# A change to a kernel

A Trainium2 kernel in Tile for eight cores. Each change is traced through the code before it is run; then its result is given, and at the end why.

## The inputs

From the reference program:

~~~python
D_MODEL = 2048
BATCH = 1
SEQ = 256
DEPTH = 1
GRID_W = 64
CTX_LEN = 256
MLA_HEADS = 8
Q_LORA = 512
KV_LORA = 256
NOPE_DIM = 128
ROPE_DIM = 64
V_DIM = 128
QK_DIM = NOPE_DIM + ROPE_DIM
ROPE_THETA = 10000.0
Q_BLOCK = 128
CHUNK = 128
SGU_GROUPS = 8
SGU_WIDTH = 1024
SGU_GROUP_DIM = SGU_WIDTH // SGU_GROUPS
D_FF = ((8 * D_MODEL // 3 + 255) // 256) * 256
N_BRANCH = 2
N_MOD = 6
EPS = 1e-6
OFF_KVC = Q_LORA
OFF_U = OFF_KVC + KV_LORA + ROPE_DIM
OFF_V = OFF_U + SGU_WIDTH
OFF_GATE = OFF_V + SGU_WIDTH
IN_COLS = OFF_GATE + N_BRANCH * D_MODEL
kernel_name = "hybrid_mla_sgu_prefix_dit_block"
_first_inputs = setup_float32
_narrow_inputs = setup_float32
~~~

The reference program's inputs, by name, type and shape, before any split over the cores:

~~~text
x: bfloat16 [1, 256, 2048]
c: bfloat16 [1, 2048]
ctx: bfloat16 [1, 256, 2048]
c_ctx: bfloat16 [2048]
w_mod: bfloat16 [1, 2048, 12288]
b_mod: bfloat16 [1, 12288]
norm1_g: bfloat16 [1, 2048]
w_in: bfloat16 [1, 2048, 6976]
q_norm_g: bfloat16 [1, 512]
kv_norm_g: bfloat16 [1, 256]
w_uq: bfloat16 [1, 512, 1536]
w_ukv: bfloat16 [1, 256, 2048]
qk_norm_q: bfloat16 [1, 192]
qk_norm_k: bfloat16 [1, 192]
sgu_norm_g: bfloat16 [1, 1024]
sgu_norm_b: bfloat16 [1, 1024]
w_spatial: bfloat16 [1, 8, 128, 128]
b_spatial: bfloat16 [1, 8, 128]
w_br_attn: bfloat16 [1, 1024, 2048]
w_br_sgu: bfloat16 [1, 1024, 2048]
w_out: bfloat16 [1, 2048, 2048]
norm2_g: bfloat16 [1, 2048]
w_ffn_in: bfloat16 [1, 2048, 11264]
w_ffn_out: bfloat16 [1, 5632, 2048]
~~~

## The kernel

This version passes the check below. Parts that the changes do not touch are left out, as marked.

~~~python
import contextlib
import ml_dtypes
import numpy as np
from concourse import bass, mybir
F32 = mybir.dt.float32
BF = mybir.dt.bfloat16
ALU = mybir.AluOpType
AF = mybir.ActivationFunctionType
AX = mybir.AxisListType
G8 = [list(range(8))]
EPS = 1e-6
WINDOW = 1100 * 1024
ALL = ("core_a", "core_b", "hbm")
def input_shard_spec():
    return {
        "x": (None, None, ALL),
        "ctx": (None, None, ALL),
        "w_uq": (None, None, ALL),
        "w_ukv": (None, None, ALL),
        "w_spatial": (None, ALL, None, None),
        "b_spatial": (None, ALL, None),
        "sgu_norm_g": (None, ALL),
        "sgu_norm_b": (None, ALL),
        "w_br_attn": (None, None, ALL),
        "w_br_sgu": (None, None, ALL),
        "w_out": (None, None, ALL),
        "norm1_g": (None, ALL),
        "norm2_g": (None, ALL),
        "w_ffn_out": (None, ALL, None),
    }
def _tables():
    n = np.arange(256)
    freqs = 10000.0 ** (-np.arange(16) / 16.0)
    row, col = n // 64, n % 64
    cos = np.zeros((64, 256))
    sin = np.zeros((64, 256))
    for base, pos in ((0, row), (32, col)):
        ang = freqs[:, None] * pos[None, :]
        cos[base:base + 16] = np.cos(ang)
        cos[base + 16:base + 32] = np.cos(ang)
        sin[base:base + 16] = -np.sin(ang)
        sin[base + 16:base + 32] = np.sin(ang)
    feat = np.concatenate([cos, sin])
    tok = np.stack([cos.T, sin.T], axis=1).reshape(2, 128, 128)
    rope = np.concatenate([feat, tok[0], tok[1]], axis=1)
    eye = np.eye(64)
    swap = np.zeros((64, 64))
    for d in range(64):
        b, o = d // 32 * 32, d % 32
        swap[b + (o + 16) % 32, d] = 1.0
    es = np.concatenate([eye, swap], axis=1)
    z = np.zeros((64, 128))
    half = np.repeat(np.eye(2), 64, axis=0)
    const = np.concatenate([np.eye(128), np.concatenate([es, z]), np.concatenate([z, es]), half], axis=1)
    return rope.astype(np.float32), const.astype(ml_dtypes.bfloat16)
def kernel(tc, ins, outs):
    nc = tc.nc
    out = outs[0]
    V, S, P, PE = nc.vector, nc.scalar, nc.gpsimd, nc.tensor
# ... lines 60 to 62 left out
    with contextlib.ExitStack() as es:
        es.enter_context(tc.manual_schedule())
        pool = es.enter_context(tc.sbuf_pool(name="sb", bufs=1))
        wp = es.enter_context(tc.sbuf_pool(name="wt", bufs=1))
        tp = es.enter_context(tc.sbuf_pool(name="tp", bufs=8))
        pm = es.enter_context(tc.psum_pool(name="pm", bufs=5))
        ps = es.enter_context(tc.psum_pool(name="ps", bufs=3))
        def sb(name, shape, dt=BF):
            return pool.tile(shape, dt, name=name)
        def wt(name, shape, offset):
            return wp.tile(shape, BF, name=name, offset=offset)
        cnt = [0]
        def tmp(shape, dt=BF):
            cnt[0] += 1
            return tp.tile(shape, dt, name=f"tmp{cnt[0]}", tag="tmp")
        def mmt(shape, dt=F32):
            cnt[0] += 1
            return pm.tile(shape, dt, name=f"mm{cnt[0]}", tag="mm")
        def smt(shape, dt=F32):
            cnt[0] += 1
            return ps.tile(shape, dt, name=f"sm{cnt[0]}", tag="sm")
        loads = []
        def load(dst, src, nbytes=131072, after=None):
            ins = nc.sync.dma_start(out=dst, in_=src)
            total = nbytes
            dep = mybir.DependencyInfo(mybir.DependencyClass.Sync, mybir.DependencyReason.DATA)
            for name, n in reversed(loads):
                total += n
                if total > WINDOW:
                    tc.add_manual_dep(ins.ins, name, dep, reason="load window")
                    break
            if after is not None:
                tc.add_manual_dep(ins.ins, after.ins.name, dep, reason="behind the exchange")
            loads.append((ins.ins.name, nbytes))
        warm_in = sb("warm_in", [128, 512])
        V.memset(warm_in[:], 0.0)
        def warm(n):
            pw_ = smt([128, 512])
            for _ in range(n):
                PE.matmul(pw_[:], lhsT=warm_in[:, 0:128], rhs=warm_in[:], start=True, stop=True)
        RA, RB, RC, RD = 0, 16384, 45056, 69632
        ss_all = sb("ss_all", [128, 8, 4], F32)
        lrecv = sb("lrecv", [128, 8, 288])
        lat_all = sb("lat_all", [128, 8, 288])
        hx_all = sb("hx_all", [128, 8, 512])
        vs_all = sb("vs_all", [128, 8, 4], F32)
        oT_all = sb("oT_all", [128, 8, 256])
        sT_all = sb("sT_all", [128, 8, 256])
        m_all = sb("m_all", [128, 2, 8, 256])
        y_all = sb("y_all", [128, 2, 8, 264])
        y2_all = sb("y2_all", [128, 8, 1], F32)
        fr = m_all
        fin = hx_all
        vecs = sb("vecs", [25, 128])
        P.memset(vecs[:], 0.0)
        wm_v = ins["w_mod"][0].rearrange("(p j) (i n) -> p j i n", j=16, i=6)
        cT = sb("cT", [128, 2, 16])
        xs = sb("xs", [128, 2, 256])
        cs = sb("cs", [128, 2, 256])
        const = sb("const", [128, 386])
        ident = const[:, 0:128]
        rope = sb("rope", [128, 512], F32)
        gkr = sb("gkr", [128, 64])
        pid = nc.sync.partition_id()
        S.dma_start(out=xs[:], in_=ins["x"][0].rearrange("(t p) f -> p t f", p=128))
        S.dma_start(out=cs[:], in_=ins["ctx"][0].rearrange("(t p) f -> p t f", p=128))
        S.dma_start(out=cT[:, 0, :], in_=ins["c"][0].rearrange("(p j) -> p j", p=128))
        S.dma_start(out=cT[:, 1, :], in_=ins["c_ctx"].rearrange("(p j) -> p j", p=128))
        P.dma_start(out=const[:], in_=const_d[:, :])
        for r0, n, w, src in (
            (0, 2, 128, ins["norm1_g"][0].rearrange("(r n) -> r n", n=128)),
            (2, 2, 128, ins["norm2_g"][0].rearrange("(r n) -> r n", n=128)),
            (4, 4, 128, ins["q_norm_g"][0].rearrange("(r n) -> r n", n=128)),
            (8, 2, 128, ins["kv_norm_g"][0].rearrange("(r n) -> r n", n=128)),
            (10, 1, 128, ins["qk_norm_q"][0:1, 0:128]),
            (11, 1, 128, ins["qk_norm_k"][0:1, 0:128]),
            (12, 1, 64, ins["qk_norm_q"][0:1, 128:192]),
        ):
            P.dma_start(out=vecs[r0:r0 + n, 0:w], in_=src)
        wm1 = wt("wm1", [128, 16, 2, 256], RA)
        j0 = 0
        for nj in (4, 4, 4, 2, 2):
            for i in range(2):
                load(wm1[:, j0:j0 + nj, i, :], wm_v[:, j0:j0 + nj, i, bass.ds(pid * 256, 256)], 65536 * nj)
            j0 += nj
            if j0 == 8:
                load(vecs[13:25, :],
                     ins["b_mod"][0].rearrange("(i n) -> i n", i=6)[:, bass.ds(pid * 256, 256)]
                     .rearrange("i (b n) -> i b n", n=128), 6144)
        wl = wt("wl", [128, 2, 832], RB + 24576)
        for j in range(2):
            load(wl[:, j, :], ins["w_in"][0, bass.ds(pid * 256 + 128 * j, 128), 0:832], 212992)
        win = wt("win", [128, 16, 768], RB)
        win_v = ins["w_in"][0].rearrange("(j p) n -> p j n", p=128)
        def load_win(c0, n, base, step, jn, after=None, qs=(0, 1, 2, 3)):
            for q in qs:
                load(win[:, q * jn:(q + 1) * jn, c0:c0 + n],
                     win_v[:, q * jn:(q + 1) * jn, bass.ds(pid * step + base, n)], 262144, after)
        wuq = sb("wuq", [128, 4, 192])
        wukv = sb("wukv", [128, 2, 256])
        load(wuq[:], ins["w_uq"][0].rearrange("(j p) n -> p j n", p=128), 393216)
        load(wukv[:], ins["w_ukv"][0].rearrange("(j p) n -> p j n", p=128))
        load(rope[:], rope_d[:, :], 262144)
        load(gkr[:], ins["qk_norm_k"][0:1, 128:192].broadcast_to([128, 64]), 32768)
        load_win(128, 128, 1856, 128, 4)
        load_win(0, 128, 832, 128, 4, None, (0, 1))
        wsp = sb("wsp", [128, 128])
        bsp = sb("bsp", [1, 128])
        gsg = sb("gsg", [128, 2, 128])
        ones = sb("ones", [128, 128])
        V.memset(ones[:], 1.0)
        ones32 = sb("ones32", [128, 128], F32)
        V.memset(ones32[:], 1.0)
        mhalf = sb("mhalf", [128, 4], F32)
        V.memset(mhalf[:], -0.5)
        def rsqrt_small(dst, src, n):
            P.tensor_tensor(dst, src, mhalf[:, 0:n], op=ALU.pow)
        with tc.collective(
            replica_groups=G8, sems=18,
            shared_outs=[t[:] for t in (ss_all, lrecv, lat_all, hx_all, vs_all, oT_all, sT_all, m_all, y_all, y2_all)],
        ) as cc:
            sems = list(cc.sems)
            def allgather(dst, src, pattern="R p f -> S p R f"):
                sem = sems.pop(0)
                inc = cc.remote_dma_broadcast_einops(dst, src, remote_sem=sem, repeat=pattern)
                trig = cc.last_trigger
                cc.wait_inc(sem, inc, acquire=[dst])
                return trig
            def alltoall(dst, src):
                sem = sems.pop(0)
                inc = cc.remote_dma_broadcast_einops(dst, src, remote_sem=sem, rearrange="R p S f -> S p R f")
                cc.wait_inc(sem, inc, acquire=[dst])
            ss = sb("ss", [128, 4], F32)
            for t in range(2):
                S.activation(tmp([128, 256])[:], xs[:, t, :], AF.Square, accum_out=ss[:, t:t + 1])
                S.activation(tmp([128, 256])[:], cs[:, t, :], AF.Square, accum_out=ss[:, 2 + t:3 + t])
            allgather(ss_all[:], ss[:])
            th = sb("th", [128, 2, 16], F32)
            S.activation(th[:], cT[:], AF.Tanh, scale=0.5)
            ch = sb("ch", [128, 2, 16], F32)
            V.tensor_scalar_mul(ch[:], cT[:], 0.5)
            sc = sb("sc", [128, 16, 2])
            V.scalar_tensor_tensor(sc[:].rearrange("p j c -> p c j"), th[:], 1.0, ch[:], op0=ALU.add, op1=ALU.mult)
            warm(18)
            pv = smt([128, 25], BF)
            PE.transpose(pv[:], vecs[:], ident[0:25, 0:25])
            vec = sb("vec", [128, 25], F32)
            V.tensor_copy(vec[:], pv[:])
            vecb = sb("vecb", [128, 1])
            V.tensor_copy(vecb[:], pv[:, 12:13])
            pgq = smt([128, 1])
            PE.matmul(pgq[:], lhsT=const[0:64, 128:256], rhs=vecb[0:64, :], start=True, stop=True)
            gq2 = sb("gq2", [128, 1], F32)
            V.tensor_copy(gq2[:], pgq[:])
            sst = sb("sst", [128, 4], F32)
            V.reduce_sum(sst[:], ss_all[:].rearrange("p r f -> p f r"), axis=AX.X)
            V.tensor_scalar(sst[:], sst[:], 1.0 / 2048, EPS, op0=ALU.mult, op1=ALU.add)
            rin = sb("rin", [128, 4], F32)
            rsqrt_small(rin[:], sst[:], 4)
            xr = sb("xr", [128, 2, 2, 256])
            for k, src in enumerate((xs, cs)):
                for t in range(2):
                    V.tensor_scalar_mul(xr[:, k, t, :], src[:, t, :], rin[:, 2 * k + t:2 * k + t + 1])
            pmod = smt([128, 4, 2])
            def mod_part1(js):
                for j in js:
                    for i in range(2):
                        for b in range(2):
                            PE.matmul(pmod[:, 2 * i + b, :], lhsT=wm1[:, j, i, 128 * b:128 * b + 128], rhs=sc[:, j, :],
                                      start=(j == 0 and i == 0 and b == 0), stop=(j == 15), skip_group_check=True)
            mod_part1(range(11))
            warm(6)
            pts = []
            for k in range(2):
                pt = smt([128, 2, 256], BF)
                for j in range(2):
                    for t in range(2):
                        PE.transpose(pt[:, j, 128 * t:128 * t + 128], xr[:, k, t, 128 * j:128 * j + 128], ident)
                pts.append(pt)
            mod_part1(range(11, 16))
            warm(4)
            mod1 = sb("mod1", [128, 4, 2], F32)
            for k in range(2):
                V.tensor_tensor(mod1[:, :, k], pmod[:, :, k], vec[:, 13:17], op=ALU.add)
            A1 = sb("A1", [128, 2, 2], F32)
            for k in range(2):
                V.scalar_tensor_tensor(A1[:, :, k], mod1[:, 2:4, k], 1.0, vec[:, 0:2], op0=ALU.add, op1=ALU.mult)
            h = sb("h", [128, 2, 2, 256])
            for k in range(2):
                pt = pts[k]
                for j in range(2):
                    if j == 0:
                        V.tensor_scalar(h[:, k, j, :], pt[:, j, :], A1[:, j, k:k + 1], mod1[:, j, k:k + 1],
                                        op0=ALU.mult, op1=ALU.add)
                    else:
                        S.activation(h[:, k, j, :], pt[:, j, :], AF.Identity, scale=A1[:, j, k:k + 1],
                                     bias=mod1[:, j, k:k + 1])
# ... lines 260 to 328 left out
            def slot(s, n=1):
                return lat_all[:, :, 32 * s:32 * (s + n)].rearrange("p R (s i) -> p s R i", i=32)
            def hchunk(k):
                return hx_all[:, k // 2, 256 * (k % 2):256 * (k % 2) + 256]
# ... lines 333 to 348 left out
            blocks = {2: wm20[:, :, 0, :], 4: wm20[:, :, 1, :], 3: wt("wm23", [128, 16, 256], RC)[:],
                      5: sb("wm25", [128, 16, 256])[:]}
            def load_mod(i, after=None, qs=range(4)):
                for q in qs:
                    load(blocks[i][:, 4 * q:4 * q + 4, :], wm_v[:, 4 * q:4 * q + 4, i, bass.ds(pid * 256, 256)], 262144,
                         after)
            def load_rows(w, nm, nj):
                for q in range(nj // 4):
                    load(w[:, 4 * q:4 * q + 4, :],
                         ins[nm][0].rearrange("(j p) n -> p j n", p=128)[:, 4 * q:4 * q + 4, :], 262144)
# ... lines 359 to 365 left out
            def gate(b):
                pg = mmt([128, 256])
                for k in range(16):
                    PE.matmul(pg[:], lhsT=win[:, k, 256 + 128 * b:384 + 128 * b], rhs=hchunk(k),
                              start=(k == 0), stop=(k == 15))
                return lambda: S.activation(gt[:, b, :], pg[:], AF.Tanh, scale=0.5)
            def u_part():
                pu = mmt([128, 256])
                for k in range(16):
                    PE.matmul(pu[:], lhsT=win[:, k, 0:128], rhs=hchunk(k), start=(k == 0), stop=(k == 15))
                ug = sb("ug", [128, 256], F32)
                S.activation(ug[:], pu[:], AF.Gelu)
                return ug
            m2 = sb("m2", [128, 8], F32)
            def mod2(i, j0=0, j1=16, pm2=None):
                pm2 = pm2 or smt([128, 2])
                for j in range(j0, j1):
                    for b in range(2):
                        PE.matmul(pm2[:, b:b + 1], lhsT=blocks[i][:, j, 128 * b:128 * b + 128],
                                  rhs=sc[:, j, 0:1], start=(j == 0 and b == 0), stop=(j == 15), skip_group_check=True)
                if j1 == 16:
                    V.tensor_tensor(m2[:, 2 * i - 4:2 * i - 2], pm2[:], vec[:, 13 + 2 * i:15 + 2 * i], op=ALU.add)
                return pm2
# ... lines 389 to 480 left out
            e2 = sb("e2", [128, 2], F32)
            V.tensor_scalar(e2[:], pq[:, 2:4], EPS / 512, EPS * EPS, op0=ALU.mult, op1=ALU.add)
            V.scalar_tensor_tensor(rq[:], pq[:, 0:2], 1.0 / 192, e2[:], op0=ALU.mult, op1=ALU.add)
            rsqrt_small(rq[:], rq[:], 2)
            kn = sb("kn", [128, 512])
            kr = sb("kr", [128, 512])
            warm(3)
            ptr = [smt([128, 4, 128], BF) for _ in range(2)]
            for src, dst in ((knt, ptr[0]), (krt, ptr[1])):
                for t in range(4):
                    PE.transpose(dst[:, t, :], src[:, t, :], ident)
            S.copy(kn[:].rearrange("p (t c) -> p t c", t=4), ptr[0][:])
            V.tensor_copy(kr[:].rearrange("p (t c) -> p t c", t=4), ptr[1][:])
            S.activation(tmp([128, 1], F32)[:], mhalf[:, 0:1], AF.Exp)
            V.tensor_scalar_mul(rq[:], rq[:], 192.0 ** -0.5)
            for t in range(4):
# ... lines 497 to 499 left out
            for t in range(2):
                c = slice(128 * t, 128 * t + 128)
                sc_ = mmt([128, 512])
                PE.matmul(sc_[:], lhsT=qn[:, c], rhs=kn[:], start=True, stop=False)
                PE.matmul(sc_[:], lhsT=qr[:, c], rhs=kr[:], start=False, stop=True)
                psc.append(sc_)
            pw = smt([128, 128], BF)
            PE.transpose(pw[:], wsp[:], ident)
            gate_done = [gate(0)]
            mx = [sb(f"mx{t}", [128, 1], F32) for t in range(2)]
# ... lines 510 to 512 left out
            dg = [sb(f"dg{t}", [128, 128]) for t in range(2)]
            pr = [tmp([128, 512]) for t in range(2)]
            for t in range(2):
                V.reduce_max(mx[t][:], psc[t][:], axis=AX.X)
# ... lines 517 to 519 left out
            vs = sb("vs", [128, 4], F32)
            V.reduce_sum(vs[:], vs_all[:].rearrange("p r f -> p f r"), axis=AX.X)
            mu = sb("mu", [128, 2], F32)
            V.tensor_scalar_mul(mu[:], vs[:, 0:2], 1.0 / 1024)
# ... lines 524 to 526 left out
            V.scalar_tensor_tensor(var[:], vs[:, 2:4], 1.0 / 1024, mu2[:], op0=ALU.mult, op1=ALU.subtract)
            V.tensor_scalar(var[:], var[:], 0.0, EPS, op0=ALU.max, op1=ALU.add)
            rstd = sb("rstd", [128, 2], F32)
            rsqrt_small(rstd[:], var[:], 2)
            ppt = []
            pm2 = mod2(2, 0, 12)
            for t in range(2):
                V.reciprocal(rs[t][:], sm[t][:])
                V.tensor_scalar_mul(dg[t][:], ident, rs[t][:, 0:1])
                p_ = mmt([128, 4, 128])
                for kb in range(4):
                    PE.matmul(p_[:, kb, :], lhsT=pr[t][:, 128 * kb:128 * kb + 128], rhs=dg[t][:], start=(kb == 0),
                              stop=True, skip_group_check=True)
                ppt.append(p_)
            S.copy(pT[:, :, 0:128], ppt[0][:])
            V.tensor_copy(pT[:, :, 128:256], ppt[1][:])
            wsT = sb("wsT", [128, 128])
            S.copy(wsT[:], pw[:])
            gate_done[0]()
            mod2(2, 12, 16, pm2)
            po = mmt([128, 256])
            for t in range(2):
                c = slice(128 * t, 128 * t + 128)
                for kb in range(4):
                    PE.matmul(po[:, c], lhsT=vv[:, kb, :], rhs=pT[:, kb, c], start=(t == 0 and kb == 0), stop=(kb == 3),
                              skip_group_check=True)
            oT = sb("oT", [128, 256])
            V.tensor_copy(oT[:], po[:])
            allgather(oT_all[:], oT[:])
            vn = sb("vn", [128, 2, 128])
            vh = tmp([128, 2, 128], F32)
            for t in range(2):
                V.tensor_scalar(vh[:, t, :], vg[:, t, :], mu[:, t:t + 1], rstd[:, t:t + 1], op0=ALU.subtract, op1=ALU.mult)
            for t in range(2):
                V.tensor_tensor(vh[:, t, :], vh[:, t, :], gsg[:, 0, :], op=ALU.mult)
            for t in range(2):
                V.tensor_tensor(vn[:, t, :], vh[:, t, :], gsg[:, 1, :], op=ALU.add)
            gate(1)()
            pmx = mmt([128, 256])
            for t in range(2):
                c = slice(128 * t, 128 * t + 128)
                PE.matmul(pmx[:, c], lhsT=vn[:, t, :], rhs=wsT[:], start=(t == 0), stop=False, skip_group_check=True)
                PE.matmul(pmx[:, c], lhsT=ones[0:1, :], rhs=bsp[0:1, :], start=False, stop=True, skip_group_check=True)
            sT = sb("sT", [128, 256])
            V.tensor_tensor(sT[:], pmx[:], ug[:], op=ALU.mult)
            allgather(sT_all[:], sT[:])
            gate(2)()
            gate(3)()
            mT = sb("mT", [128, 2, 2, 128])
            xn = sb("xn", [128, 2, 256], F32)
            y = sb("y", [128, 2, 2, 132])
            V.memset(y[:, :, :, 128:132], 0.0)
            for th in range(2):
                c = slice(128 * th, 128 * th + 128)
                pbr = []
                for w, src in ((wba, oT_all), (wbs, sT_all)):
                    dst = mmt([128, 2, 128])
                    for b in range(2):
                        for hh in range(8):
                            PE.matmul(dst[:, b, :], lhsT=w[:, hh, 128 * b:128 * b + 128], rhs=src[:, hh, c],
                                      start=(b == 0 and hh == 0), stop=(hh == 7), skip_group_check=True)
                    pbr.append(dst)
                pa, pb = pbr
                ma = tmp([128, 2, 128], F32)
                mb = tmp([128, 2, 128], F32)
                V.scalar_tensor_tensor(ma[:], gt[:, 0:2, c], 1.0, pa[:], op0=ALU.add, op1=ALU.mult)
                V.scalar_tensor_tensor(mb[:], gt[:, 2:4, c], 1.0, pb[:], op0=ALU.add, op1=ALU.mult)
                V.tensor_tensor(mT[:, th], ma[:], mb[:], op=ALU.add)
                trig = allgather(m_all[:, th], mT[:, th].rearrange("p b t -> p (b t)"))
                if th == 0:
                    load_mod(3, trig, range(1, 4))
                    wfi = wt("wfi", [128, 16, 1408], RA)
                    wfi_v = ins["w_ffn_in"][0].rearrange("(j p) n -> p j n", p=128)
                    wfo = wt("wfo", [128, 6, 2048], RC)
                    def load_ffn(q0, q1, after):
                        for c0, n, jn, qs in ((0, 256, 4, q0), (256, 448, 2, q1)):
                            for q in qs:
                                for hf in range(2):
                                    load(wfi[:, jn * q:jn * q + jn, 704 * hf + c0:704 * hf + c0 + n],
                                         wfi_v[:, jn * q:jn * q + jn, bass.ds(pid * 704 + 5632 * hf + c0, n)],
                                         256 * n * jn, after)
                        if q1:
                            for j in range(6):
                                n = 128 if j < 5 else 64
                                for hf in range(2):
                                    load(wfo[0:n, j, 1024 * hf:1024 * hf + 1024],
                                         ins["w_ffn_out"][0, 128 * j:128 * j + n, 1024 * hf:1024 * hf + 1024], 2048 * n)
                            load_mod(5)
                    load_ffn(range(1), (), None)
            mod2(4)
            g1h = sb("g1h", [128, 2], F32)
            V.tensor_scalar_mul(g1h[:], m2[:, 0:2], 0.5)
            A2 = sb("A2", [128, 2], F32)
            V.scalar_tensor_tensor(A2[:], m2[:, 4:6], 1.0, vec[:, 2:4], op0=ALU.add, op1=ALU.mult)
            r2 = sb("r2", [128, 2, 128], F32)
            def sumsq(sq):
                p2 = smt([128, 1])
                for b in range(2):
                    PE.matmul(p2[:], lhsT=sq[:, b, :], rhs=ones[:, 0:1], start=(b == 0), stop=(b == 1))
                return p2
            for th in range(2):
                c = slice(128 * th, 128 * th + 128)
                pw_ = mmt([128, 2, 128])
                for b in range(2):
                    for k in range(16):
                        PE.matmul(pw_[:, b, :], lhsT=wo[:, k, 128 * b:128 * b + 128],
                                  rhs=m_all[:, th, k // 2, 128 * (k % 2):128 * (k % 2) + 128],
                                  start=(b == 0 and k == 0), stop=(k == 15), skip_group_check=True)
                if th == 1:
                    p2 = sumsq(sq2)
# ... lines 637 to 640 left out
                for b in range(2):
                    V.scalar_tensor_tensor(xn[:, b, c], pw_[:, b, :], g1h[:, b:b + 1], xT[:, b, c], op0=ALU.mult,
                                           op1=ALU.add)
                    if b == 0:
                        S.activation(y[:, th, b, 0:128], xn[:, b, c], AF.Copy, scale=A2[:, b:b + 1])
                    else:
                        V.tensor_scalar_mul(y[:, th, b, 0:128], xn[:, b, c], A2[:, b:b + 1])
                trig = allgather(y_all[:, th], y[:, th].rearrange("p b t -> p (b t)"))
                if th == 0:
                    load_ffn(range(1, 4), range(8), trig)
                sq2 = tmp([128, 2, 128])
                S.activation(sq2[:], xn[:, :, c], AF.Square)
            S.activation(tmp([128, 1], F32)[:], mhalf[:, 0:1], AF.Silu)
            xnt = sb("xnt", [128, 2, 256], F32)
            def transpose_xn(t):
                px = smt([128, 256])
                for b in range(2):
                    PE.transpose(px[:, 128 * b:128 * b + 128], xn[:, b, 128 * t:128 * t + 128], ident32[:])
                S.copy(xnt[:, t, :], px[:])
            w5 = sb("w5", [128, 16, 128])
            act = sb("act", [128, 6, 256])
            V.memset(act[64:128, 5, :], 0.0)
            drs = [sb(f"dr{th}", [128, 128], F32) for th in range(2)]
            def norm2_stats(th):
                r2c = sb(f"r2c{th}", [128, 1], F32)
                src = y_all[:, 1, :, 130:132] if th == 0 else y2_all[:]
                V.reduce_sum(r2c[:], src, axis=AX.XY)
                V.tensor_scalar(r2c[:], r2c[:], 1.0 / 2048, EPS, op0=ALU.mult, op1=ALU.add)
                rsqrt_small(r2c[:], r2c[:], 1)
                V.tensor_scalar_mul(drs[th][:], ident32[:], r2c[:, 0:1])
            def norm2(th):
                pr2 = smt([128, 128])
                PE.matmul(pr2[:], lhsT=ones32[:], rhs=drs[th][:], start=True, stop=True)
                S.copy(r2[:, th, :], pr2[:])
            def w_a(j, k):
                return wfi[:, k, 128 * j:128 * j + 128]
            def w_b(j, k):
                return wfi[:, k, 704 + 128 * j:832 + 128 * j]
            def w_t(j, k):
                return w5[:, k, :]
            class Block:
                def __init__(self, cols, th):
                    self.cols, self.th, self.N, self.per = cols, th, 128 + th, 4 - th
                    self.banks = []
                    for g in range(0, len(cols), self.per):
                        self.banks.append(mmt([128, min(self.per, len(cols) - g), self.N]))
                def view(self, e):
                    return self.banks[e // self.per][:, e % self.per, :]
                def run(self, k0, k1):
                    for k in range(k0, k1):
                        rhs = y_all[:, self.th, k // 2, 132 * (k % 2):132 * (k % 2) + self.N]
                        for e, (w, j) in enumerate(self.cols):
                            PE.matmul(self.view(e), lhsT=w(j, k), rhs=rhs, start=(k == 0 and e % self.per == 0),
                                      stop=(k == 15), skip_group_check=True)
                def evict(self, sh):
                    self.sh, self.out, th = sh, [], self.th
                    for g, bank in enumerate(self.banks):
                        n = bank.shape[1]
                        if th == 1:
                            V.tensor_copy(sh[:, self.per * g:self.per * g + n], bank[:, :, 128])
                        o = tmp([128, n, 128], F32)
                        V.tensor_tensor(o[:], bank[:, :, 0:128], r2[:, th:th + 1, :].broadcast_to([128, n, 128]),
                                        op=ALU.mult)
                        self.out.append(o)
                def act(self):
                    th = self.th
                    c = slice(128 * th, 128 * th + 128)
                    pend = []
                    for e in range(0, len(self.cols), 2):
                        j = self.cols[e][1]
                        tl = lambda q: self.out[q // self.per][:, q % self.per, :]
                        if j < 5:
                            n, a, b, sa_, sb_ = 128, tl(e), tl(e + 1), self.sh[:, e:e + 1], self.sh[:, e + 1:e + 2]
                        else:
                            n = 64
                            a, sa_ = tl(e)[0:64], self.sh[0:64, e:e + 1]
                            if th == 1:
                                V.tensor_copy(self.sh[0:64, e + 1:e + 2], self.sh[64:128, e:e + 1])
                            bt = tmp([64, 128], F32)
                            V.tensor_copy(bt[:], tl(e)[64:128])
                            b, sb_ = bt[:], self.sh[0:64, e + 1:e + 2]
                        sa = tmp([n, 128], F32)
                        S.activation(sa[:], a, AF.Silu, bias=sa_)
                        pend.append((act[0:n, j, c], b, sb_, sa))
                    for dst, b, sb_, sa in pend:
                        V.scalar_tensor_tensor(dst, b, sb_, sa[:], op0=ALU.add, op1=ALU.mult)
            cols0 = [(w, j) for j in (0, 1) for w in (w_a, w_b)]
            cols1 = [(w, j) for j in (2, 3, 4) for w in (w_a, w_b)] + [(w_t, 5)]
            sh0 = sb("sh0", [128, 8], F32)
            sh1 = sb("sh1", [128, 8], F32)
            def s2():
                p2 = sumsq(sq2)
                t_ = sb("s21", [128, 1], F32)
                V.tensor_copy(t_[:], p2[:])
                return t_[:]
            B00 = Block(cols0, 0)
            B00.run(0, 2)
            allgather(y2_all[:], s2())
            norm2_stats(0)
            norm2_stats(1)
            B00.run(2, 4)
            transpose_xn(0)
            transpose_xn(1)
            B01 = Block(cols0, 1)
            B01.run(0, 4)
            for k in (4, 8):
                B00.run(k, k + 4)
                B01.run(k, k + 4)
            norm2(0)
            B00.run(12, 16)
            norm2(1)
            B01.run(12, 16)
            for q in range(8):
                for hf in range(2):
                    P.tensor_copy(w5[:, 2 * q:2 * q + 2, 64 * hf:64 * hf + 64],
                                  wfi[:, 2 * q:2 * q + 2, 704 * hf + 640:704 * hf + 704])
            B00.evict(sh0)
            B01.evict(sh0)
            B11 = Block(cols1, 1)
            B11.run(0, 4)
            B10 = Block(cols1, 0)
            B10.run(0, 4)
            B01.act()
            B00.sh = sh0
            B00.act()
            B11.run(4, 16)
            P.memset(wfo[64:128, 5, :], 0.0)
            B11.evict(sh1)
            B11.act()
            B10.run(4, 16)
            B10.evict(sh1)
            B10.act()
            pP = wt("pP", [128, 2, 2048], RD)
            fo = sb("fo", [128, 2, 256])
            fin_v = fin[:].rearrange("p r (t f) -> p t r f", t=2)
            g2r = sb("g2r", [128, 256], F32)
            def ffn_out(t, q):
                pf = mmt([128, 512])
                for j in range(6):
                    PE.matmul(pf[:], lhsT=act[:, j, 128 * t:128 * t + 128], rhs=wfo[:, j, 512 * q:512 * q + 512],
                              start=(j == 0), stop=(j == 5))
                if q % 2 == 0:
                    V.tensor_copy(pP[:, t, 512 * q:512 * q + 512], pf[:])
                else:
                    S.copy(pP[:, t, 512 * q:512 * q + 512], pf[:])
                if q == 3:
                    alltoall(fr[:, t], pP[:, t, :].rearrange("p (S f) -> p S f", S=8))
            def g2_row():
                mod2(5)
                dg2 = tmp([128, 2, 128], F32)
                for b in range(2):
                    V.tensor_scalar_mul(dg2[:, b, :], ident32[:], m2[:, 6 + b:7 + b])
                pg2 = smt([128, 256])
                for b in range(2):
                    PE.matmul(pg2[:, 128 * b:128 * b + 128], lhsT=ones32[:], rhs=dg2[:, b, :], start=(b == 0),
                              stop=True, skip_group_check=True)
                V.tensor_copy(g2r[:], pg2[:])
            def finish(t):
                pz = smt([128, 256])
                for r in range(8):
                    PE.matmul(pz[:], lhsT=ident, rhs=fr[:, t, r, :], start=(r == 0), stop=(r == 7))
                gg = tmp([128, 256], F32)
                V.tensor_tensor(gg[:], pz[:], g2r[:], op=ALU.mult)
                V.tensor_tensor(fo[:, t, :], gg[:], xnt[:, t, :], op=ALU.add)
                allgather(fin_v[:, t], fo[:, t, :])
                nc.sync.dma_start(out=out[0, 128 * t:128 * t + 128, :].rearrange("p (r f) -> p r f", r=8),
                                  in_=fin_v[:, t])
            pfs = [mmt([128, 512]) for _ in range(3)]
            for j in range(6):
                for q in range(3):
                    PE.matmul(pfs[q][:], lhsT=act[:, j, 128:256], rhs=wfo[:, j, 512 * q:512 * q + 512],
                              start=(j == 0), stop=(j == 5))
            for q in range(3):
                (S.copy if q % 2 else V.tensor_copy)(pP[:, 1, 512 * q:512 * q + 512], pfs[q][:])
            ffn_out(1, 3)
            g2_row()
            for q in range(2):
                ffn_out(0, q)
            finish(1)
            for q in range(2, 4):
                ffn_out(0, q)
            warm(9)
            finish(0)
~~~

## The check

Each version is built for the chip and then run in the instruction-level simulator with its race detector on. The run must end, and the outputs must be finite and agree with the reference within bounds. A version can fail by a data race, a semaphore race, a deadlock, NaN or inf, wrong values, a read of memory that it has not written, or a refusal by the build. The simulator fills memory that was never written with NaN and refuses most reads of bytes that still belong to an earlier tile. Tile gives a tile its slot at its first write; tiles of one tag take their slots in the order in which the code first writes them, while other ready work may be reordered; a deadlock over slots is found when the kernel is built.

## Change 1, to the kernel above

~~~diff
--- before.py
+++ after.py
@@ -26,7 +26,7 @@
         "w_out": (None, None, ALL),
         "norm1_g": (None, ALL),
         "norm2_g": (None, ALL),
-        "w_ffn_out": (None, ALL, None),
+        "w_ffn_out": (None, None, ALL),
     }
 def _tables():
     n = np.arange(256)
@@ -106,13 +106,18 @@
         lat_all = sb("lat_all", [128, 8, 288])
         hx_all = sb("hx_all", [128, 8, 512])
         vs_all = sb("vs_all", [128, 8, 4], F32)
-        oT_all = sb("oT_all", [128, 8, 256])
-        sT_all = sb("sT_all", [128, 8, 256])
+        os_all = sb("os_all", [128, 2, 8, 256])
+        oT_all, sT_all = os_all[:, 0], os_all[:, 1]
         m_all = sb("m_all", [128, 2, 8, 256])
         y_all = sb("y_all", [128, 2, 8, 264])
         y2_all = sb("y2_all", [128, 8, 1], F32)
-        fr = m_all
-        fin = hx_all
+        f_c0 = hx_all
+        f_c1, f_t = [], []
+        for buf in (os_all, m_all):
+            flat = buf[:].rearrange("p a r f -> p (a r f)")
+            f_c1.append(flat[:, 0:3072].rearrange("p (r f) -> p r f", r=8))
+            f_t.append(flat[:, 3072:3584].rearrange("p (i f) -> p i f", i=4))
+        fin = y_all[:, :, :, 0:256]
         vecs = sb("vecs", [25, 128])
         P.memset(vecs[:], 0.0)
         wm_v = ins["w_mod"][0].rearrange("(p j) (i n) -> p j i n", j=16, i=6)
@@ -178,8 +183,8 @@
         def rsqrt_small(dst, src, n):
             P.tensor_tensor(dst, src, mhalf[:, 0:n], op=ALU.pow)
         with tc.collective(
-            replica_groups=G8, sems=18,
-            shared_outs=[t[:] for t in (ss_all, lrecv, lat_all, hx_all, vs_all, oT_all, sT_all, m_all, y_all, y2_all)],
+            replica_groups=G8, sems=20,
+            shared_outs=[t[:] for t in (ss_all, lrecv, lat_all, hx_all, vs_all, os_all, m_all, y_all, y2_all)],
         ) as cc:
             sems = list(cc.sems)
             def allgather(dst, src, pattern="R p f -> S p R f"):
@@ -552,7 +557,7 @@
                               skip_group_check=True)
             oT = sb("oT", [128, 256])
             V.tensor_copy(oT[:], po[:])
-            allgather(oT_all[:], oT[:])
+            allgather(oT_all, oT[:])
             vn = sb("vn", [128, 2, 128])
             vh = tmp([128, 2, 128], F32)
             for t in range(2):
@@ -569,7 +574,7 @@
                 PE.matmul(pmx[:, c], lhsT=ones[0:1, :], rhs=bsp[0:1, :], start=False, stop=True, skip_group_check=True)
             sT = sb("sT", [128, 256])
             V.tensor_tensor(sT[:], pmx[:], ug[:], op=ALU.mult)
-            allgather(sT_all[:], sT[:])
+            allgather(sT_all, sT[:])
             gate(2)()
             gate(3)()
             mT = sb("mT", [128, 2, 2, 128])
@@ -597,7 +602,7 @@
                     load_mod(3, trig, range(1, 4))
                     wfi = wt("wfi", [128, 16, 1408], RA)
                     wfi_v = ins["w_ffn_in"][0].rearrange("(j p) n -> p j n", p=128)
-                    wfo = wt("wfo", [128, 6, 2048], RC)
+                    wfo = wt("wfo", [128, 44, 256], RC)
                     def load_ffn(q0, q1, after):
                         for c0, n, jn, qs in ((0, 256, 4, q0), (256, 448, 2, q1)):
                             for q in qs:
@@ -605,13 +610,6 @@
                                     load(wfi[:, jn * q:jn * q + jn, 704 * hf + c0:704 * hf + c0 + n],
                                          wfi_v[:, jn * q:jn * q + jn, bass.ds(pid * 704 + 5632 * hf + c0, n)],
                                          256 * n * jn, after)
-                        if q1:
-                            for j in range(6):
-                                n = 128 if j < 5 else 64
-                                for hf in range(2):
-                                    load(wfo[0:n, j, 1024 * hf:1024 * hf + 1024],
-                                         ins["w_ffn_out"][0, 128 * j:128 * j + n, 1024 * hf:1024 * hf + 1024], 2048 * n)
-                            load_mod(5)
                     load_ffn(range(1), (), None)
             mod2(4)
             g1h = sb("g1h", [128, 2], F32)
@@ -658,8 +656,13 @@
                     PE.transpose(px[:, 128 * b:128 * b + 128], xn[:, b, 128 * t:128 * t + 128], ident32[:])
                 S.copy(xnt[:, t, :], px[:])
             w5 = sb("w5", [128, 16, 128])
-            act = sb("act", [128, 6, 256])
-            V.memset(act[64:128, 5, :], 0.0)
+            act_c0 = sb("act_c0", [128, 2, 256])
+            act_c1 = [sb(f"act_c1{th}", [128, 3, 128]) for th in range(2)]
+            act_t = [sb(f"act_t{th}", [64, 128]) for th in range(2)]
+            def act_dst(j, th):
+                if j < 2:
+                    return act_c0[:, j, 128 * th:128 * th + 128]
+                return act_c1[th][:, j - 2, :] if j < 5 else act_t[th][:]
             drs = [sb(f"dr{th}", [128, 128], F32) for th in range(2)]
             def norm2_stats(th):
                 r2c = sb(f"r2c{th}", [128, 1], F32)
@@ -704,7 +707,6 @@
                         self.out.append(o)
                 def act(self):
                     th = self.th
-                    c = slice(128 * th, 128 * th + 128)
                     pend = []
                     for e in range(0, len(self.cols), 2):
                         j = self.cols[e][1]
@@ -721,7 +723,7 @@
                             b, sb_ = bt[:], self.sh[0:64, e + 1:e + 2]
                         sa = tmp([n, 128], F32)
                         S.activation(sa[:], a, AF.Silu, bias=sa_)
-                        pend.append((act[0:n, j, c], b, sb_, sa))
+                        pend.append((act_dst(j, th), b, sb_, sa))
                     for dst, b, sb_, sa in pend:
                         V.scalar_tensor_tensor(dst, b, sb_, sa[:], op0=ALU.add, op1=ALU.mult)
             cols0 = [(w, j) for j in (0, 1) for w in (w_a, w_b)]
@@ -751,9 +753,8 @@
             norm2(1)
             B01.run(12, 16)
             for q in range(8):
-                for hf in range(2):
-                    P.tensor_copy(w5[:, 2 * q:2 * q + 2, 64 * hf:64 * hf + 64],
-                                  wfi[:, 2 * q:2 * q + 2, 704 * hf + 640:704 * hf + 704])
+                P.tensor_copy(w5[:, 2 * q:2 * q + 2, :].rearrange("p k (h f) -> p k h f", h=2),
+                              wfi[:, 2 * q:2 * q + 2, :].rearrange("p k (h f) -> p k h f", h=2)[:, :, :, 640:704])
             B00.evict(sh0)
             B01.evict(sh0)
             B11 = Block(cols1, 1)
@@ -763,28 +764,48 @@
             B01.act()
             B00.sh = sh0
             B00.act()
+            trig = allgather(f_c0[:], act_c0[:].rearrange("p j t -> p (j t)"))
+            wo_v = ins["w_ffn_out"][0].rearrange("(R x) n -> x R n", R=8)
+            def load_wfo(js):
+                for j in js:
+                    for g in range(2):
+                        load(wfo[:, 8 * j + 4 * g:8 * j + 4 * g + 4, :], wo_v[128 * j:128 * j + 128, 4 * g:4 * g + 4, :],
+                             262144, trig)
+            load_wfo((0, 1))
+            load_mod(5)
+            load_wfo((2, 3, 4))
+            for r in range(8):
+                load(wfo[16 * r:16 * r + 16, 40:44, :],
+                     wo_v[640:704, r, :].rearrange("(i p) n -> p i n", p=16), 32768)
             B11.run(4, 16)
-            P.memset(wfo[64:128, 5, :], 0.0)
+            def exchange_c1(th):
+                allgather(f_c1[th], act_c1[th][:].rearrange("p j t -> p (j t)"))
+                allgather(f_t[th], act_t[th][:].rearrange("(i p) f -> i p f", p=16), "R i p f -> S (R p) i f")
             B11.evict(sh1)
             B11.act()
+            exchange_c1(1)
             B10.run(4, 16)
             B10.evict(sh1)
             B10.act()
-            pP = wt("pP", [128, 2, 2048], RD)
+            exchange_c1(0)
             fo = sb("fo", [128, 2, 256])
-            fin_v = fin[:].rearrange("p r (t f) -> p t r f", t=2)
             g2r = sb("g2r", [128, 256], F32)
-            def ffn_out(t, q):
-                pf = mmt([128, 512])
-                for j in range(6):
-                    PE.matmul(pf[:], lhsT=act[:, j, 128 * t:128 * t + 128], rhs=wfo[:, j, 512 * q:512 * q + 512],
-                              start=(j == 0), stop=(j == 5))
-                if q % 2 == 0:
-                    V.tensor_copy(pP[:, t, 512 * q:512 * q + 512], pf[:])
-                else:
-                    S.copy(pP[:, t, 512 * q:512 * q + 512], pf[:])
-                if q == 3:
-                    alltoall(fr[:, t], pP[:, t, :].rearrange("p (S f) -> p S f", S=8))
+            pf = [None, mmt([128, 256])]
+            pf[0] = mmt([128, 256])
+            def out_c0(t):
+                for i in range(16):
+                    j, r = i // 8, i % 8
+                    PE.matmul(pf[t][:], lhsT=f_c0[:, r, 256 * j + 128 * t:256 * j + 128 * t + 128], rhs=wfo[:, i, :],
+                              start=(i == 0), stop=False, skip_group_check=True)
+            def out_c1(t, c):
+                for i in range(28):
+                    if i < 24:
+                        j, r = i // 8, i % 8
+                        a = f_c1[t][:, r, 128 * j:128 * j + 128]
+                    else:
+                        a = f_t[t][:, i - 24, :]
+                    PE.matmul(pf[t][:, c], lhsT=a, rhs=wfo[:, 16 + i, c], start=False, stop=(i == 27),
+                              skip_group_check=True)
             def g2_row():
                 mod2(5)
                 dg2 = tmp([128, 2, 128], F32)
@@ -795,29 +816,19 @@
                     PE.matmul(pg2[:, 128 * b:128 * b + 128], lhsT=ones32[:], rhs=dg2[:, b, :], start=(b == 0),
                               stop=True, skip_group_check=True)
                 V.tensor_copy(g2r[:], pg2[:])
-            def finish(t):
-                pz = smt([128, 256])
-                for r in range(8):
-                    PE.matmul(pz[:], lhsT=ident, rhs=fr[:, t, r, :], start=(r == 0), stop=(r == 7))
-                gg = tmp([128, 256], F32)
-                V.tensor_tensor(gg[:], pz[:], g2r[:], op=ALU.mult)
-                V.tensor_tensor(fo[:, t, :], gg[:], xnt[:, t, :], op=ALU.add)
-                allgather(fin_v[:, t], fo[:, t, :])
-                nc.sync.dma_start(out=out[0, 128 * t:128 * t + 128, :].rearrange("p (r f) -> p r f", r=8),
-                                  in_=fin_v[:, t])
-            pfs = [mmt([128, 512]) for _ in range(3)]
-            for j in range(6):
-                for q in range(3):
-                    PE.matmul(pfs[q][:], lhsT=act[:, j, 128:256], rhs=wfo[:, j, 512 * q:512 * q + 512],
-                              start=(j == 0), stop=(j == 5))
-            for q in range(3):
-                (S.copy if q % 2 else V.tensor_copy)(pP[:, 1, 512 * q:512 * q + 512], pfs[q][:])
-            ffn_out(1, 3)
+            def finish(t, c):
+                gg = tmp([128, c.stop - c.start], F32)
+                V.tensor_tensor(gg[:], pf[t][:, c], g2r[:, c], op=ALU.mult)
+                V.tensor_tensor(fo[:, t, c], gg[:], xnt[:, t, c], op=ALU.add)
+                allgather(fin[:, t, :, c], fo[:, t, c])
+                if c.stop == 256:
+                    nc.sync.dma_start(out=out[0, 128 * t:128 * t + 128, :].rearrange("p (r f) -> p r f", r=8),
+                                      in_=fin[:, t])
+            out_c0(1)
+            out_c0(0)
             g2_row()
-            for q in range(2):
-                ffn_out(0, q)
-            finish(1)
-            for q in range(2, 4):
-                ffn_out(0, q)
-            warm(9)
-            finish(0)
+            out_c1(1, slice(0, 256))
+            finish(1, slice(0, 256))
+            for c in (slice(0, 128), slice(128, 256)):
+                out_c1(0, c)
+                finish(0, c)
~~~

### Trace

1. The diff, in order.
- `w_ffn_out` is sharded on columns, so a core holds [5632, 256].
- `os_all` [128,2,8,256] replaces `oT_all` and `sT_all`. `f_c0` is `hx_all`; `f_c1`/`f_t` are views of `os_all` (t=0) and `m_all` (t=1); `fin` is `y_all[..., 0:256]`.
- `sems` goes from 18 to 20; `shared_outs` names `os_all`.
- `wfo` becomes [128,44,256] at RC; its loads and `load_mod(5)` move behind the c0 exchange.
- `act` splits into `act_c0`, `act_c1`, `act_t`; its memset and that of `wfo` go.
- The `w5` copies merge.
- Partial-sum `alltoall` and `pP` go; `pf[0..1]` accumulate over all ranks, with `out_c0`, `out_c1` and `finish(t, c)`.

2. Weight indices. D_FF is 5632 = 8·704, so `"(R x) n -> x R n"` gives x=704. `load_wfo` for j=0 writes `wfo` rows 0..3 and 4..7, row 8j+r holding x 128j..128j+127 of rank r. j=4 writes 32..39. The tail writes `wfo[16r:16r+16, 40:44, :]`, where partition 16r+p at row 40+i holds x=640+16i+p. Together 44 rows and 128 partitions are written, so the removed memset guarded nothing that remains.

3. Matching activations. `out_c0` at i=0 uses r=0, j=0; at i=9 it uses j=1, r=1, columns 256+128t, against `wfo` row 9. `act_c0` flattened is 256j+token, so it matches. `out_c1` at i=0 uses row 16, i.e. j=2 with `act_c1` index 0; i=23 uses row 39; i=24..27 use rows 40..43 with `f_t[t][:, i-24, :]`. `act_t` row 16i+p lands at partition 16R+p, position i, under `"R i p f -> S (R p) i f"`. All 128 partitions of `f_t` are covered by 8 ranks × 16. The products agree with the weights.

4. Is the tail's source operand legal? `act_t[th][:].rearrange("(i p) f -> i p f", p=16)` spreads partitions over two leading dims. The Trainium skill's DMA page warns that an SBUF-side pattern whose later dim steps whole partitions builds and mis-addresses. If `remote_dma_broadcast_einops` issued this as one descriptor pattern, values would be wrong. The call names i and p as separate axes and puts p on the destination partition, so the helper has to decompose it by i into four 16-partition blocks to satisfy the pattern. The helper's body is not printed; this remains a residual risk, not a shown fault.

5. Semaphore count. Visible `sems.pop(0)` users before the change: ss, oT, sT, two m, two y, y2, two alltoalls, two fin, so 12. Buffers `lrecv`, `lat_all`, `hx_all` and `vs_all` need at least one each, in omitted lines: 16. The change removes 4 (two alltoalls, two fin) and adds c0 1, c1 2, tails 2, fin 3, so 8. The total is 20 with one exchange per hidden buffer, equal to `sems=20`. The old constant 18 would have carried two spare; more than four hidden exchanges would empty the list. The deciding lines are left out, but the minimum fits exactly.

6. Remote writes into `hx_all`. Can a peer's c0 land while this core still reads `hchunk`? `u_part` feeds `sT`, and `gate(0..3)` feeds `gt`, then `mT`, sent as `m_all`. A sender reaches `act_c0` only after B00 and B01, which consume `y_all` from every rank; each rank's y follows its `m_all` arrivals. So every printed read precedes the send through semaphores.

7. Remote writes into `os_all` and `m_all`. `oT_all`/`sT_all` are last read for `pa`, `pb`, which feed `mT` for both th. `f_c1[1]` spans `m_all` elements 0..3071, thus both th halves; the tail 3072..3583 stays in th=1. The last read is `wo` for th=1, feeding `y[:, 1]`. B11 at the sender needs all ranks' `y_all[:, 1]` before c1 is sent. Closed for both.

8. Remote writes into `y_all`. `finish(1)` writes `fin[:, 1]`. Readers of `y_all[:, 1]` are B01, B11 and `norm2_stats(0)` on columns 130:132. The sender's `pf[1]` consumes every rank's `f_c0`, `f_c1[1]` and `f_t[1]`; rank R's c0 follows B00 evicted with `r2`, hence the statistics, and its c1[1] follows B11. `finish(0, c)` writes `y_all[:, 0]`; `pf[0]` needs every rank's `f_c1[0]`, produced from B10, the last reader. Rank R's B10 may still run during `finish(1)`, but it reads the other half.

9. PSUM. `pm` has 5 banks: B11 takes 3 (per=3, 7 columns), B10 takes 2. `pf[1]` is created first and written first by `out_c0(1)`, after B11's eviction; `pf[0]` is next. Start is set only at i=0 over 256 columns; `out_c1` accumulates without start, with columns split for t=0. `finish(0, 0:128)` reads that bank while `out_c1(0, 128:256)` would write it. Does a bank conflict arise? The kernel uses tracked PSUM tiles, so same-bank accesses of two engines are serialised: the matmuls wait for V's read. V does not wait on the later half, so there is no cycle. Reading the bank midway changes no written bits.

10. Tag `tmp`, 8 slots. B11 uses 3 outs, one `bt`, 4 `sa`: 8. All `sa` are freed by the final V loop. B10 uses 2+1+4 = 7. The split destinations add none. `gg` and `dg2` come later.

11. Other new operands. The `w5` copy has both sides [128,2,2,64] in SBUF, legal for GpSimd. `act_t` is written on partitions 0..63 by inputs at 0..63. `wfo` ends at 45056+22528 = 67584, below RD. `g2_row` reads block 5, loaded by `load_mod(5)` after the local trigger; that load waits on no later PE work.

12. Ends and waits. `fin[:, 0, :, 0:128]` and `128:256` have separate semaphores with `acquire` on each; the store reads `fin[:, 0]` after both. Every core issues c0, c1(1), t(1), c1(0), t(0), then fin in one order, each send preceding its wait, so no cross-core cycle follows.

13. The riskiest access is the overwrite of `y_all` by `fin`, closed by `pf[t]` consuming every rank's `f_c1[t]`. Residual doubt lies in the two-dim partition source and the semaphore total. The forecast is a pass.

Verdict before the run: it passes the check (chance of passing: 73 in 100).

### Result

The version was refused by the build.

~~~text
AssertionError: an SBUF operand that walks partition rows in a dim other than its first is built with AP.rearrange_multi_partition, not passed as a plain AP: AP(tensor=Tile(name='act_t1_1151', shape=VecI64([128, 128]), dtype=dt.bfloat16, base_partition=0, manual_sbuf_range=None, manual_base_name=None, donated_from=None), offset=0, ap=[[2048, 4], [128, 16], [1, 128]], const_val=None, runtime_checks=(), dep_tracking_offset=None)
~~~

## Trying a fix

The build refuses an SBUF operand of `act_t1` whose pattern is `[[2048, 4], [128, 16], [1, 128]]`. One partition row of `act_t` is 128 elements, so the step 128 walks 16 partitions and the step 2048 walks four blocks of 16. Partition rows are thus walked in dim 1 as well as dim 0. The line at fault is the tail's `allgather` in `exchange_c1`, which passes `act_t[th][:].rearrange("(i p) f -> i p f", p=16)` as a plain AP; step 4 left that to the helper. `exchange_c1(1)` runs first, hence `act_t1`; the same line serves `act_t0`. The repair has to build this source as a multi-partition operand, by the call that the message names, with the order and the destination unchanged. The `load` of the tail slices one block of 16 partitions per rank and needs nothing.

~~~diff
--- before.py
+++ after.py
@@ -781,5 +781,6 @@
             def exchange_c1(th):
                 allgather(f_c1[th], act_c1[th][:].rearrange("p j t -> p (j t)"))
-                allgather(f_t[th], act_t[th][:].rearrange("(i p) f -> i p f", p=16), "R i p f -> S (R p) i f")
+                allgather(f_t[th], act_t[th][:].rearrange_multi_partition("(i p) f -> i p f", p=16),
+                          "R i p f -> S (R p) i f")
             B11.evict(sh1)
             B11.act()
~~~

The source becomes the kind of operand that the message asks for, while the elements and their places stay as traced, so the products still match `wfo` rows 40 to 43. The main risk is that the call takes other arguments, or that the destination, taken in the order i, p, f, meets the same refusal. The semaphore total of 20 and the later reuse of buffers have not been tested yet and could hide a second fault. Chance of passing: 66 in 100.

The patched version passed the check.

The run confirms that the tail's source is accepted in the multi-partition form with the printed arguments and that the destination order needs no change. It also clears the forecast's two doubts within the check: 20 semaphores suffice, and reusing the buffers raises no race. The patch cures the fault for the check, giving up nothing of the change and adding no wait. The patched version was not run on a chip.

## Why change 1 failed

The rule that decides comes from the message: a plain AP may walk partition rows in its first dim only, and an operand that walks them in a later dim has to be declared through the constructor for that case. The Trainium skill's SBUF and DMA pages have a like rule for compute operands and for an SBUF-side DMA access pattern: partitions are taken from dim 0 alone. Before the change the printed broadcasts kept p as their single partition dim; the exchanges in the left-out lines are not printed, and they built as they stood.

On a chip. The build refuses this version, so no program exists and nothing reaches a chip.

The trace in hindsight. Step 4 stood on the failing line and cited the right warning, then closed it with "the helper has to decompose it by i into four 16-partition blocks to satisfy the pattern". That assumes a behaviour because the code needs it. The split of the partition axis and the order of its two parts were printed, so the steps could have been written out and held against the cited page. The step also looked for harm only in wrong values at run time, whereas the builder asserts on such an operand before anything runs. The other broadcast sources printed keep p as the single partition dim, such as `"p j t -> p (j t)"`, so no printed line that had passed vouched for this form. Step 13 then named the overwrite of `y_all` as the riskiest access, left this operand as residual doubt, and forecast a pass.

Step 5's total of 20 is sound as a minimum, and the patched version bears out that 20 suffice.

To carry over. When a change sends an SBUF tile through a rearrange that splits its partition axis, write out the resulting step and count pairs; if any dim after the first steps whole partition rows, a plain AP is not a valid operand, and a destination pattern that would need it does not make it one.
